# A change to a kernel

A Trainium2 kernel in Tile. Each change is traced through the code before it is run; then its result is given, and at the end why.

## The inputs

From the reference program:

~~~python
D_MODEL = 2048
BATCH = 1
SEQ = 256
DEPTH = 1
HY_WIDTH = D_MODEL // 2
ATT_WIDTH = D_MODEL - HY_WIDTH
HY_ORDER = 2
HY_SHORT = 3
HY_EMB = 33
HY_BANDS = (HY_EMB - 1) // 2
HY_FFN = 64
HY_DIRS = 2
HY_TARGET = 1e-2
HY_FAST_DECAY = 0.3
HY_SLOW_DECAY = 1.5
HEAD_DIM = 128
N_HEADS = ATT_WIDTH // HEAD_DIM
N_KV_HEADS = 2
Q_PER_KV = N_HEADS // N_KV_HEADS
KV_WIDTH = N_KV_HEADS * HEAD_DIM
ROPE_THETA = 10000.0
ROPE_AXIS_DIM = HEAD_DIM // 2
GRID_W = 64
Q_BLOCK = 128
IN_WIDTH = (HY_ORDER + 1) * HY_WIDTH + ATT_WIDTH + 2 * KV_WIDTH
N_EXPERTS = 16
EXPERT_FF = 1536
CAPACITY_FACTOR = 2
NORM_EPS = 1e-6
DN_ALPHA = (2 * DEPTH) ** 0.25
DN_BETA = (8 * DEPTH) ** -0.25
kernel_name = "hymba_hyena_gqa_axial_ec_moe_deepnorm"
~~~

The reference program's inputs, by name, type and shape:

~~~text
x: float32 [1, 256, 2048]
w_in: float32 [2048, 4608]
b_in: float32 [4608]
hy_conv_w: float32 [3, 3072]
hy_conv_b: float32 [3072]
hy_ffn_w1: float32 [33, 64]
hy_ffn_b1: float32 [64]
hy_sin_f1: float32 [64]
hy_ffn_w2: float32 [64, 64]
hy_ffn_b2: float32 [64]
hy_sin_f2: float32 [64]
hy_ffn_w3: float32 [64, 4096]
hy_decay: float32 [2, 2, 1024]
hy_skip: float32 [2, 1024]
q_norm: float32 [128]
k_norm: float32 [128]
g_hy: float32 [1024]
g_attn: float32 [1024]
w_out: float32 [2048, 2048]
ln1_g: float32 [2048]
ln1_b: float32 [2048]
w_router: float32 [2048, 16]
b_router: float32 [16]
w_gate: float32 [16, 2048, 1536]
w_up: float32 [16, 2048, 1536]
w_down: float32 [16, 1536, 2048]
ln2_g: float32 [2048]
ln2_b: float32 [2048]
~~~

## The kernel

This version passes the check below. Parts that the changes do not touch are left out, as marked.

~~~python
import itertools
import math
from contextlib import ExitStack
import numpy as np
import concourse.bass as bass
import concourse.tile as tile
from concourse import mybir
F32 = mybir.dt.float32
FR = mybir.dt.float32r
AF = mybir.ActivationFunctionType
ALU = mybir.AluOpType
AX = mybir.AxisListType
D = 2048
L = 256
KD = D // 128
HW = 1024
NCT = HW // 128
NH = 8
E = 16
FF = 1536
CAP = 32
EPS = 1e-6
ALPHA = 2.0 ** 0.25
SLOT = 3072
OUT_CHUNKS = [(0, 384), (384, 384), (768, 384), (1152, 384), (1536, 256), (1792, 256)]
EG = 2
NU = 24
FIRST = [("b", 0), ("b", 1), ("b", 2), ("b", 3), ("d", 0), ("d", 1), ("d", 2), ("d", 3),
         ("a", 0), ("a", 1), ("a", 2), ("c", 0), ("x", 0), ("c", 1), ("c", 2)]
SECOND = [("b", 0, 1), ("b", 1, 1), ("b", 2, 2), ("d", 0, 2), ("d", 2, 2), ("l", 0, 3), ("l", 3, 3)]
CYCLE = [("b", 0, 4), ("d", 0, 4), ("l", 0, 3), ("l", 3, 3)]
CLOSING = [("b", 0, 4), ("d", 0, 4)] + [("m", z, 1) for z in range(4)] + [("b", z, 1) for z in range(4)] + [
    ("d", z, 1) for z in range(3)]
MAGIC = 12582912.0
KL = OUT_CHUNKS[-1][0] // 128
RA = 3
NSPLIT = 4
AHEAD = 2
FSTEP = 3
ROPE_LAG, SOFT_LAG = 3, 2
WARM, HOT1, HOT2 = 3, 4, 14
PI2 = [6.28125, 0.0019350051879882812, 3.0199159819e-07]
def constants():
    i = np.arange(128)
    tau = i + 0.5
    k = np.stack([i, 255 - i])
    th = 2.0 * math.pi * (k + 0.5) / 512.0
    ang = tau[:, None, None] * th[None]
    cf, sf = np.cos(ang), np.sin(ang)
    l = 2 * i[:, None] + np.arange(2)[None]
    al = l[:, :, None] * th[0][None, None]
    fc, fs = np.cos(al), np.sin(al)
    ic = np.cos(ang).transpose(2, 1, 0) / 256.0
    si = np.sin(ang).transpose(2, 1, 0) / 256.0
    f4 = np.float32
    inv = f4(1.0) / (f4(10000.0) ** (np.arange(0, 64, 2, dtype=f4) / f4(64)))
    tok = np.arange(L)
    rang = np.concatenate([(tok // 64).astype(f4)[:, None] * inv, (tok % 64).astype(f4)[:, None] * inv], 1)
    rc, rs = np.cos(rang), np.sin(rang)
    rc2 = np.concatenate([rc, rc], 1).reshape(2, 128, 128).transpose(1, 0, 2)
    rs2 = np.concatenate([-rs, rs], 1).reshape(2, 128, 128).transpose(1, 0, 2)
    t = np.linspace(0.0, 1.0, L, dtype=f4)
    nt = -t[l]
    mix = [cf, sf, fc, fs, ic, si, nt, rc2, rs2]
    mix = np.concatenate([m.reshape(128, -1).astype(f4) for m in mix], 1)
    w = f4(2.0 * math.pi) * np.arange(L, dtype=f4)[:, None] / f4(L)
    f = np.linspace(1e-4, 15, 16, dtype=f4)[None]
    emb = np.concatenate([t[:, None], np.cos(f * w), -np.sin(f * w)], 1).astype(f4)
    embt = emb[l.T.reshape(-1)].T
    sel = np.zeros((128, 16), f4)
    for g in range(4):
        sel[32 * g + np.arange(16), np.arange(16)] = 1.0
    base = np.concatenate([np.eye(128, dtype=f4), sel, np.tile(np.arange(1, 33, dtype=f4), (128, 1)),
                           np.ones((128, 1), f4), np.full((128, 1), ALPHA, f4)], 1)
    return np.ascontiguousarray(mix), np.ascontiguousarray(embt), np.ascontiguousarray(base)
def plan():
    segs = [(u, 1, home, r) for u, (home, r) in enumerate(FIRST)]
    turns = list(SECOND)
    while len(FIRST) + sum(n for _, _, n in turns + CLOSING) < E * NU:
        turns += CYCLE
    u = len(FIRST)
    for home, r, n in turns + CLOSING:
        segs.append((u, n, home, r))
        u += n
    assert u == E * NU
    return segs
def layout(i):
    c = np.ascontiguousarray
    n = {k: np.asarray(v) for k, v in i.items()}
    x = n["x"].reshape(L, D)
    o = {}
    o["mixc"], embt, o["base"] = constants()
    o["xt"] = c(x.T.reshape(KD, 128, L).transpose(1, 0, 2))
    o["xr"] = c(x.reshape(2, 128, D).transpose(1, 0, 2))
    dei = np.concatenate([np.arange(0, 128, 2), np.arange(1, 128, 2)])
    cols = []
    qo, ko, vo = 3 * HW, 3 * HW + 1024, 3 * HW + 1280
    cols += [ko + dei, ko + 128 + dei, vo + np.arange(128), vo + 128 + np.arange(128)]
    cols += [qo + h * 128 + dei for h in range(NH)]
    qkv = np.concatenate(cols)
    hy = np.concatenate([j * HW + ct * 128 + np.arange(128) for ct in range(NCT) for j in range(3)])
    perm = np.concatenate([hy, qkv])
    w = n["w_in"][:, perm].reshape(2, 8, 128, 12, 384)
# ... lines 104 to 106 left out
    for j in range(3):
        s = slice(j * HW, (j + 1) * HW)
        hp[:, :, 5 * j] = n["b_in"][s].reshape(NCT, 128).T
        for m in range(3):
# ... lines 111 to 140 left out
    o["ws"] = np.concatenate([units[u:u + m].transpose(1, 0, 2).reshape(-1) for u, m, _, _ in plan()])
    o["rows"] = c(np.stack([n["ln1_g"], n["ln1_b"], n["ln2_g"], n["ln2_b"]]).reshape(1, 4 * D))
    return o
ORDER = ["mixc", "base", "xt", "xr", "win", "bqkv", "par", "nrm", "ffn", "emb", "w3", "dec", "wo",
         "ws", "rows"]
def body(tc, a, out, upto=None):
    nc = tc.nc
    V, S, G, T, Q = nc.vector, nc.scalar, nc.gpsimd, nc.tensor, nc.sync
    main = ExitStack()
    def bcast(ap, n, off=0):
        return bass.AP(tensor=ap.tensor, offset=ap.offset + off, ap=[[0, 128], [1, n]])
    per = main.enter_context(tc.tile_pool(name="per", bufs=1, side="left"))
    s0, s1 = ExitStack(), ExitStack()
    ring_a = s0.enter_context(tc.tile_pool(name="ra", bufs=RA, side="left"))
    s1b = ExitStack()
    pb = s1b.enter_context(tc.tile_pool(name="pb", bufs=1, side="left"))
    s1a = ExitStack()
    pa = s1a.enter_context(tc.tile_pool(name="pa", bufs=1, side="left"))
    s1h = ExitStack()
    wk = s1h.enter_context(tc.tile_pool(name="wk", bufs=2, side="right"))
    psum = main.enter_context(tc.tile_pool(name="psum", bufs=2, space=bass.MemoryType.PSUM))
    def slot():
        return ring_a.tile([128, SLOT], F32, name="w", tag="w")
    homes = {}
    segs = plan()
    holds = {u + z: k for k, (u, m, _, _) in enumerate(segs) for z in range(m)}
    held = {}
    def source(u, m, c0, cn):
        ws = a["ws"]
        return bass.AP(tensor=ws.tensor, offset=ws.offset + u * 128 * SLOT + c0, ap=[[m * SLOT, 128], [1, cn]])
    def fetch(k):
        u, m, home, r = segs[k]
        if home == "l" and "l" not in homes:
            s0.close()
            homes["l"] = s1.enter_context(tc.tile_pool(name="rl", bufs=1, side="left")).tile(
                [128, 6 * SLOT], F32, name="wl")
        if home == "m" and "m" not in homes:
            s1.close()
            homes["m"] = main.enter_context(tc.tile_pool(name="rm", bufs=1, side="left"))
        if home in ("a", "c", "m"):
            p = ring_a if home == "a" else homes[home]
            w = p.tile([128, SLOT], F32, name="w", tag="w", bufs=4 if home == "m" else None)
        elif home == "x":
            w = homes["x"]
        else:
            w = homes[home][:, r * SLOT:(r + m) * SLOT]
        for z in range(m):
            held[u + z] = w[:, z * SLOT:(z + 1) * SLOT]
        if u + m == E * NU:
            for z in range(2):
                h = SLOT // 2
                Q.dma_start(w[:, z * h:(z + 1) * h], source(u, m, z * h, h))
        else:
            Q.dma_start(w[:, :m * SLOT], source(u, m, 0, m * SLOT))
    def weights(e, z, s):
        u = (e * 3 + z) * 8 + s
        if u not in held:
            fetch(holds[u])
        return held.pop(u)
    def bank(shape, tag="m"):
        return psum.tile(shape, F32, name=tag, tag=tag, bufs=4 if tag == "m" else 2)
    def big(dt=F32):
        return per.tile([128, 4096], dt, name="big", tag="big", bufs=2)
    base = per.tile([128, 178], F32, name="base")
    par = per.tile([128, 456], F32, name="par")
    ident = base[:, 0:128]
    sel = base[:, 128:144]
    iota = base[:, 144:176]
    ones = base[:, 176:177]
    alpha = base[:, 177:178]
    g1, b1 = par[:, 0:16], par[:, 16:32]
    wr = par[:, 32:288].rearrange("p (k e) -> p k e", e=E)
    br = par[:, 288:304]
    g_att = par[:, 304:312]
    hp = par[:, 312:456].rearrange("p (c n) -> p c n", n=18)
    mh = per.tile([128, 8], F32, name="mh")
    V.memset(mh, -0.5)
    nb = per.tile([128, 2, 2], F32, name="nb")
    G.memset(nb, 1.0)
    def rsqrt(o, v, shape):
        G.tensor_tensor(o, v, mh[:, 0:1].to_broadcast(shape) if len(shape) == 2 else
                        mh[:, None, 0:1].to_broadcast(shape), op=ALU.pow)
    warm = wk.tile([128, 512], F32, name="warm", tag="dc", bufs=1)
    G.memset(warm, 0.0)
    pw = bank([128, 512])
    for _ in range(WARM):
        T.matmul(pw, warm[:, :128], warm, start=True, stop=True)
    emb = wk.tile([33, 320], F32, name="emb", tag="w3", bufs=2)
    ffn = wk.tile([128, 68], F32, name="ffn", bufs=1)
    pre = wk.tile([128, 8], F32, name="pre", tag="y", bufs=1)
    V.memset(pre, 0.0)
    S.activation(pre, pre, AF.Sin)
    xh = big(FR).rearrange("p (k t) -> p k t", t=L)
    xl = big(FR).rearrange("p (k t) -> p k t", t=L)
    wt = {}
    def load_win(i):
        wt[i] = []
        for h in range(2):
            t = slot()
            Q.dma_start(t, a["win"][i, h])
            wt[i].append(t)
    def xload(k, n, tag, bufs):
        s = wk.tile([128, 256 * n], F32, name="xs", tag=tag, bufs=bufs)
        Q.dma_start(s, a["xt"][:, k:k + n, :].rearrange("p k t -> p (k t)"))
        dh = xh[:, k:k + n, :].rearrange("p k t -> p (k t)")
        S.activation(dh, s, AF.Copy)
        V.tensor_tensor(xl[:, k:k + n, :].rearrange("p k t -> p (k t)"), s, dh.bitcast(F32), op=ALU.subtract)
    def split(src, n):
        h = pb.tile([128, 768], FR, name="sh", bufs=NSPLIT)
        l = pb.tile([128, 768], FR, name="sl", bufs=NSPLIT)
        S.activation(h[:, :n], src, AF.Copy)
        V.tensor_tensor(l[:, :n], src, h[:, :n].bitcast(F32), op=ALU.subtract)
        return h, l
    w0 = [slot()]
    def wpart(h, q, n):
        Q.dma_start(w0[h][:, q * 768:(q + n) * 768], a["win"][0, h, :, q * 768:(q + n) * 768])
    for u, (tag, bufs) in enumerate([("t1", 1), ("t2", 1), ("gt", 2), ("gt", 2), ("pm", 1), ("t1", 1), ("t2", 1), ("gt", 2)]):
        if u == 4:
            w0.append(slot())
        xload(2 * u, 2, tag, bufs)
        wpart(u // 4, u % 4, 1)
# ... lines 262 to 266 left out
    def wnext(q, n):
        Q.dma_start(w1[0][:, q * 768:(q + n) * 768], a["win"][1, 0, :, q * 768:(q + n) * 768])
    wnext(0, 1)
    Q.dma_start(par, a["par"])
    wnext(1, 1)
    Q.dma_start(base, a["base"])
    mixc = wk.tile([128, 1538], F32, name="mixc", bufs=1)
    Q.dma_start(mixc, a["mixc"][:, 0:1538])
# ... lines 275 to 277 left out
    CF, SF, FC, FS, IC, IS = [tab(n) for n in range(6)]
    NT = mixc[:, 1536:1538]
    h2 = wk.tile([128, 2, 128], FR, name="h2", bufs=1)
    def sine(dst, ps, b, f, n):
        t = wk.tile([128, n], F32, name="sa", tag="hw", bufs=2)
        r = wk.tile([128, n], F32, name="sb", tag="hw", bufs=2)
        for i, p in enumerate(ps):
            V.tensor_scalar(t[:, i * 128:(i + 1) * 128], p, b, f, op0=ALU.add, op1=ALU.mult)
        V.tensor_scalar(r, t, 1.0 / (2.0 * math.pi), MAGIC, op0=ALU.mult, op1=ALU.add)
        V.tensor_scalar(r, r, -MAGIC, None, op0=ALU.add)
        for cst in PI2:
            V.scalar_tensor_tensor(t, r, -cst, t, op0=ALU.mult, op1=ALU.add)
        V.tensor_scalar(t, t, 3.1415925, -3.1415925, op0=ALU.min, op1=ALU.max)
        S.activation(dst, t, AF.Sin)
    def filter_mlp():
        p1 = bank([128, 128])
        for z in range(2):
            T.matmul(p1[64 * z:64 * z + 64, :], emb[:, 256:320], emb[:, 128 * z:128 * z + 128], start=True, stop=True)
        h1 = wk.tile([128, 128], F32, name="h1", tag="dc", bufs=1)
        sine(h1, [p1], ffn[:, 64:65], ffn[:, 65:66], 128)
# ... lines 298 to 301 left out
        for z in range(2):
            zs = slice(64 * z, 64 * z + 64)
            for q in range(2):
                T.matmul(p2[z][64 * q:64 * q + 64, :], ffn[zs, 0:64], h1[zs, :], start=True, stop=True)
        hf = wk.tile([128, 256], F32, name="hf", tag="sqy", bufs=1)
        sine(hf, p2, ffn[:, 66:67], ffn[:, 67:68], 256)
        hr = h2.rearrange("p z l -> p (z l)")
        S.activation(hr, hf, AF.Copy)
        V.tensor_tensor(hr[64:128], hf[64:128], hr[64:128].bitcast(F32), op=ALU.subtract)
        yield
        yield
    tabs = pa.tile([128, 2, 2, 2, 128], F32, name="tabs")
    def rope_tables():
        rcs = wk.tile([128, 2, 2, 128], F32, name="rcs", tag="t2", bufs=1)
        Q.dma_start(rcs.rearrange("p z a b -> p (z a b)"), a["mixc"][:, 1538:2050])
        nrm = wk.tile([128, 512], F32, name="nrm", tag="w3", bufs=2)
        Q.dma_start(nrm, bcast(a["nrm"], 512))
        for m in range(2):
            for z, tb_ in enumerate((rcs[:, 0], rcs[:, 1])):
                gsl = nrm[:, (2 * m + z) * 128:(2 * m + z + 1) * 128]
                G.tensor_tensor(tabs[:, m, z], tb_, gsl[:, None, :].to_broadcast([128, 2, 128]), op=ALU.mult)
    mxh = [p.tile([128, KD // 2, L], FR, name="mxh") for p in (pa, pb)]
    mxl = [p.tile([128, KD // 2, L], FR, name="mxl") for p in (pa, pb)]
    sqa = pa.tile([128, L], F32, name="sqa")
    sqh = pa.tile([128, L], F32, name="sqh")
    rr = per.tile([128, 2, 2], F32, name="rr")
    kT = pa.tile([128, 2, L], F32, name="kT")
    vt = pa.tile([128, 2, 2, 128], F32, name="vt")
    rsq = pa.tile([128, 2, NH], F32, name="rsq")
    nrsq = pa.tile([128, 2, NH], F32, name="nrsq")
    qts = {}
    def units(srcs, n, per_unit, mm):
        todo = [(t, u) for t in srcs for u in range(per_unit)]
        parts = {}
        def prep(i):
            if i < len(todo):
                t, u = todo[i]
                parts[i] = split(t[:, u * n:(u + 1) * n], n)
        for i in range(AHEAD):
            prep(i)
        for i in range(len(todo)):
            prep(i + AHEAD)
            mm(i, *parts.pop(i))
            yield
    def qkv_proj(i, box):
        ts = wt.pop(NCT + i)
        ps = [bank([128, 512], f"ip{t}") for t in range(2)]
        box.extend(ps)
        def mm(kp, h, l):
            for kk in range(2):
                k = 2 * kp + kk
                c = slice(kk * 384, (kk + 1) * 384)
                for t in range(2):
                    ts_ = slice(t * 128, (t + 1) * 128)
                    o = ps[t][:, :384]
                    T.matmul(o, xh[:, k, ts_], h[:, c], start=k == 0, stop=False)
                    T.matmul(o, xl[:, k, ts_], h[:, c], start=False, stop=False)
                    T.matmul(o, xh[:, k, ts_], l[:, c], start=False, stop=k == KD - 1)
        yield from units(ts, 768, 4, mm)
    def qkv_post(i, ps):
        bq = pa.tile([128, 384], F32, name="bq", bufs=1)
        Q.dma_start(bq, bcast(a["bqkv"], 384, i * 384))
        raw = pa.tile([128, 2, 3, 128], F32, name="raw", bufs=1)
        for t in range(2):
            if i < 2:
                vs = slice(256, 384) if i == 0 else slice(0, 128)
                V.tensor_tensor(vt[:, t, i, :], ps[t][:, vs], bq[:, vs], op=ALU.add)
            qs = slice(0, 256) if i == 0 else slice(128, 384) if i == 1 else slice(0, 384)
            n = (qs.stop - qs.start) // 128
            V.tensor_tensor(raw[:, t, :n].rearrange("p h d -> p (h d)"), ps[t][:, qs], bq[:, qs], op=ALU.add)
        ss = pa.tile([128, 2, 3], F32, name="ss", bufs=2)
        for t in range(2):
            for j in range(n):
                jk = pa.tile([128, 128], F32, name="jk", bufs=1)
                S.activation(jk, raw[:, t, j], AF.Square, accum_out=ss[:, t, j:j + 1])
        r = pa.tile([128, 2, 3], F32, name="r", bufs=2)
# ... lines 378 to 386 left out
        for t in range(2):
            ta = pa.tile([128, 3, 128], F32, name="ta", bufs=2)
            tb = pa.tile([128, 3, 128], F32, name="tb", bufs=1)
# ... lines 390 to 403 left out
        for j in range(n):
# ... lines 405 to 409 left out
            else:
                dst = pa.tile([128, L], F32, name="qT", bufs=3)
# ... lines 412 to 423 left out
    def attend(h):
# ... lines 425 to 429 left out
        st = pa.tile([128, 2, 4], F32, name="st", bufs=2)
        V.tensor_reduce(st[:, :, 0], ps, axis=AX.X, op=ALU.max)
        V.tensor_tensor(st[:, :, 1], st[:, :, 0], nrsq[:, :, h], op=ALU.mult)
        p = pa.tile([128, 2, L], F32, name="p", bufs=2)
# ... lines 434 to 441 left out
        pt = bank([128, 2, L])
# ... lines 443 to 445 left out
        pT = pa.tile([128, 2, L], F32, name="pT", bufs=1)
        S.activation(pT, pt, AF.Copy)
        yield True
        po = bank([128, L])
# ... lines 450 to 456 left out
        else:
            sq = pa.tile([128, L], F32, name="sq", bufs=1)
            S.activation(sq, po, AF.Square)
            G.tensor_tensor(sqa, sqa, sq, op=ALU.add)
    def filters(ct):
        gt = wk.tile([128, 2, 2, 2, 128], F32, name="gt", bufs=2)
        gts[ct] = gt
        w3 = wk.tile([128, 512], F32, name="w3", bufs=2)
        Q.dma_start(w3, a["w3"][ct])
        dc = wk.tile([128, 512], F32, name="dc", bufs=1)
        Q.dma_start(dc, bcast(a["dec"], 512, ct * 512))
        S.activation(dc, dc, AF.Abs)
        wh = wk.tile([128, 512], FR, name="wh", tag="hw", bufs=2)
        wl = wk.tile([128, 512], FR, name="wl", tag="hw", bufs=2)
# ... lines 471 to 473 left out
        G.tensor_tensor(wl, w3, wh.bitcast(F32), op=ALU.subtract)
        yield
        pm = wk.tile([128, 2, 2, L], F32, name="pm", bufs=1)
# ... lines 477 to 480 left out
        for z in range(2):
            hw = wk.tile([128, 512], F32, name="hw", bufs=2)
# ... lines 483 to 488 left out
        for z, tb_ in enumerate((FC, FS)):
# ... lines 490 to 494 left out
            ev = wk.tile([128, 2, 128], F32, name="ev", bufs=1)
# ... lines 496 to 503 left out
    def conv(u, cti, o, dcol, y):
        cs = wk.tile([128, 2, 128], F32, name="cs", bufs=2)
# ... lines 506 to 508 left out
        pt = bank([128, 2, 128])
        for z in range(2):
            T.transpose(pt[:, z, :], cs[:, z, :], ident)
        ct = wk.tile([128, 2, 128], F32, name="cst", bufs=2)
# ... lines 513 to 520 left out
        t1 = wk.tile([128, 2, 2, 128], F32, name="t1", bufs=1)
        t2 = wk.tile([128, 2, 2, 128], F32, name="t2", bufs=1)
# ... lines 523 to 541 left out
        def mm(kp, h, l):
            for kk in range(2):
                k = 2 * kp + kk
                for j in range(3):
                    c = slice(kk * 384 + j * 128, kk * 384 + (j + 1) * 128)
                    o = os_[j]
                    T.matmul(o, h[:, c], xh[:, k, :], start=k == 0 and j != 1, stop=False, skip_group_check=True)
                    T.matmul(o, h[:, c], xl[:, k, :], start=False, stop=False, skip_group_check=True)
                    T.matmul(o, l[:, c], xh[:, k, :], start=False, stop=k == KD - 1, skip_group_check=True)
        yield from units(ts, 768, 4, mm)
    def hy_mix(ct, os_):
        us = []
        for j in range(3):
            pd = wk.tile([128, L + 2], F32, name="pd", bufs=2)
# ... lines 556 to 558 left out
            u = wk.tile([128, L], F32, name=f"u{j}", bufs=2)
# ... lines 560 to 563 left out
        y = wk.tile([128, L], F32, name="y", bufs=1)
        yield from conv(us[0], ct, 0, hp[:, ct, 15:16], y)
        V.tensor_tensor(us[1], us[1], y, op=ALU.mult)
        y = wk.tile([128, L], F32, name="y", bufs=1)
        yield from conv(us[1], ct, 1, hp[:, ct, 16:17], y)
        V.tensor_tensor(us[2], us[2], y, op=ALU.mult)
# ... lines 570 to 575 left out
        else:
            sq = wk.tile([128, L], F32, name="sqy", bufs=1)
            G.tensor_tensor(sq, y, y, op=ALU.mult)
            G.tensor_tensor(sqh, sqh, sq, op=ALU.add)
    def token_rms(sq, z):
        pr = bank([128, 2])
        for t in range(2):
            T.matmul(pr[:, t:t + 1], sq[:, t * 128:(t + 1) * 128], ones, start=True, stop=True)
        V.tensor_scalar(rr[:, z], pr, 1.0 / HW, EPS, op0=ALU.mult, op1=ALU.add)
        rsqrt(rr[:, z], rr[:, z], [128, 2])
    gts, done = {}, set()
    side = []
    def tick():
        for g in list(side):
            if next(g, True):
                side.remove(g)
    def first_filters():
        yield
        yield from filter_mlp()
        yield from filters(0)
    for i in range(NCT + 4):
# ... lines 597 to 610 left out
        if i == NCT:
            s1h.close()
            homes["b"] = main.enter_context(tc.tile_pool(name="rb", bufs=1, side="right")).tile(
# ... lines 614 to 620 left out
    gb_ = pa.tile([128, KD, E], F32, name="gb_", tag="raw", bufs=1)
    V.tensor_tensor(gb_, wr, b1[:, :, None].to_broadcast([128, KD, E]), op=ALU.mult)
    gw = wr
    V.tensor_tensor(gw, wr, g1[:, :, None].to_broadcast([128, KD, E]), op=ALU.mult)
    gs = pb.tile([128, 2, E], F32, name="gs")
    V.tensor_reduce(gs[:, 0, :], gw.rearrange("p k e -> p e k"), axis=AX.X, op=ALU.add)
    V.tensor_reduce(gs[:, 1, :], gb_.rearrange("p k e -> p e k"), axis=AX.X, op=ALU.add)
    rb = per.tile([128, 2, E], F32, name="rb")
    def router_consts():
        pc = bank([128, 2, E])
        T.matmul(pc.rearrange("p z e -> p (z e)"), ones.to_broadcast([128, 128]), gs.rearrange("p z e -> p (z e)"),
                 start=True, stop=True)
        V.tensor_copy(rb[:, 0, :], pc[:, 0, :])
        V.tensor_tensor(rb[:, 1, :], pc[:, 1, :], br, op=ALU.add)
    bs = per.tile([128, 2, 8, 6], F32, name="bs")
    pls = []
    def out_proj(half, c0, cn, ps):
        t_ = slot()
        Q.dma_start(t_[:, :8 * cn], a["wo"][half, :, 8 * c0:8 * (c0 + cn)])
        def mm(kp, h, l):
            for kk in range(2):
                k = 2 * kp + kk
                c = slice(kk * cn, (kk + 1) * cn)
                first, last = kp + kk == 0, kp == 3 and kk == 1
                for t in range(2):
                    ts_ = slice(t * 128, (t + 1) * 128)
                    o = ps[t][:, :cn]
                    T.matmul(o, mxh[half][:, k, ts_], h[:, c], start=first, stop=False)
                    T.matmul(o, mxl[half][:, k, ts_], h[:, c], start=False, stop=False)
                    T.matmul(o, mxh[half][:, k, ts_], l[:, c], start=False, stop=last)
        yield from units([t_], 2 * cn, 4, mm)
    def route_chunk(c0, cn):
        for k in range(c0 // 128, (c0 + cn) // 128):
            pt = bank([128, L])
# ... lines 655 to 670 left out
    def route_fold():
        lt = spare[:, 3]
        S.activation(lt, pls[0], AF.Copy)
        yield
        pls.append(bank([128, 2, E]))
        for t in range(2):
            T.matmul(pls[1][:, t, :], lt[:, t * 128:(t + 1) * 128], sel, start=t == 0, stop=False,
                     skip_group_check=True)
    for half in (0, 1):
        for ci, (c0, cn) in enumerate(OUT_CHUNKS):
            if half == 1 and ci == 0:
# ... lines 682 to 685 left out
                homes["d"] = main.enter_context(tc.tile_pool(name="rd", bufs=1, side="right")).tile(
# ... lines 687 to 696 left out
            if half == 0 and ci == 3:
                room = big()
                spare = room[:, SLOT:].rearrange("p (n t) -> p n t", t=L)
                homes["x"] = room[:, :SLOT]
                fetch(12)
            for t in range(2):
                rs_ = res[:, t, c0:c0 + cn]
                V.scalar_tensor_tensor(rs_, ps[t][:, :cn], rr[:, half, t:t + 1], rs_, op0=ALU.mult, op1=ALU.add)
            if half == 1:
                while side:
                    tick()
                side.append(route_chunk(c0, cn) if ci < len(OUT_CHUNKS) - 2 else itertools.chain(
                    route_chunk(c0, cn), route_fold() if ci < len(OUT_CHUNKS) - 1 else ()))
                for q in range(c0 // 256, (c0 + cn) // 256):
                    for t in range(2):
                        V.bn_stats(bs[:, t, q, :], res[:, t, q * 256:(q + 1) * 256])
    while side:
        tick()
    s1b.close()
    pm_ = main.enter_context(tc.tile_pool(name="pm", bufs=1, side="right"))
    homes["c"] = s0.enter_context(tc.tile_pool(name="rc", bufs=3, side="left"))
    def moments(bs, pre=None):
        mv = per.tile([128, 6, 2], F32, name="mv", bufs=2)
        for t in range(2):
            V.bn_aggr(mv[:, 0:2, t], bs[:, t])
        V.tensor_scalar(mv[:, 2], mv[:, 1], EPS, None, op0=ALU.add)
        G.tensor_tensor(mv[:, 3], mv[:, 2], mh[:, 0:2], op=ALU.pow)
        if pre:
            pre(mv)
        V.scalar_tensor_tensor(mv[:, 4], mv[:, 0], -1.0, mv[:, 3], op0=ALU.mult, op1=ALU.mult)
        return mv
    pg = pls[1]
    xn = res
    aff = per.tile([128, 2, E], F32, name="aff")
    def center(mv):
        V.tensor_scalar(mv[:, 5], mv[:, 0], -1.0, None, op0=ALU.mult)
        for t in range(2):
            V.scalar_tensor_tensor(aff[:, t], rb[:, 0], mv[:, 5, t:t + 1], pg[:, t], op0=ALU.mult, op1=ALU.add)
    mv = moments(bs, center)
    for t in range(2):
        V.scalar_tensor_tensor(aff[:, t], aff[:, t], mv[:, 3, t:t + 1], rb[:, 1], op0=ALU.mult, op1=ALU.add)
    sm = per.tile([128, 2, 3], F32, name="sm")
    V.tensor_reduce(sm[:, :, 0], aff, axis=AX.X, op=ALU.max)
    V.tensor_tensor(aff, aff, sm[:, :, 0:1].to_broadcast([128, 2, E]), op=ALU.subtract)
    S.activation(aff, aff, AF.Exp)
    V.tensor_reduce(sm[:, :, 1], aff, axis=AX.X, op=ALU.add)
    V.reciprocal(sm[:, :, 2], sm[:, :, 1])
    V.tensor_tensor(aff, aff, sm[:, :, 2:3].to_broadcast([128, 2, E]), op=ALU.mult)
    for q in range(4):
        for t in range(2):
            cs = slice(q * 512, (q + 1) * 512)
            S.activation(xn[:, t, cs], res[:, t, cs], AF.Identity, bias=mv[:, 4, t:t + 1], scale=mv[:, 3, t:t + 1])
    hot = bank([128, 512], "ip0")
    def warm_up(n, src):
        for _ in range(n):
            T.matmul(hot[:, :256], ident, src, start=True, stop=True)
    warm_up(HOT1, spare[:, (KD - 1) % 3])
    pf = bank([E, L])
    for t in range(2):
        T.transpose(pf[:, t * 128:(t + 1) * 128], aff[:, t, :], ident)
    at = pm_.tile([E, L], F32, name="at", tag="h")
    gtm = pm_.tile([E, L], F32, name="gtm", tag="g4")
    eqm = pm_.tile([E, L], F32, name="eqm", tag="hT")
    cg = pm_.tile([E, L], F32, name="cg", tag="xg")
    ce = pm_.tile([E, L], F32, name="ce", tag="sc", bufs=2)
    m8 = pm_.tile([E, 32], F32, name="m8")
    nq = pm_.tile([E, 1], F32, name="nq")
# ... lines 764 to 771 left out
    V.tensor_tensor_scan(cg, gtm, gtm, 0.0, op0=ALU.add, op1=ALU.bypass)
    V.tensor_tensor_scan(ce, eqm, eqm, nq[:, 0:1], op0=ALU.add, op1=ALU.bypass)
    G.tensor_tensor(cg, cg, gtm, op=ALU.mult)
    V.tensor_tensor(ce, ce, eqm, op=ALU.mult)
    warm_up(HOT2, par[:, :256])
    psl = bank([128, 2, E])
    for t in range(2):
        ts_ = slice(t * 128, (t + 1) * 128)
        T.matmul(psl[:, t, :], cg[:, ts_], ident[:E, :E], start=True, stop=False)
        T.matmul(psl[:, t, :], ce[:, ts_], ident[:E, :E], start=False, stop=True)
    slt = pm_.tile([128, 2, E], F32, name="slt")
    ohs = {}
    def onehot(g, src):
        oh = ohs[g] = pm_.tile([128, 2, EG, CAP], F32, name="oh", bufs=2)
        for t in range(2):
            V.tensor_tensor(oh[:, t], iota[:, None, :].to_broadcast([128, EG, CAP]),
                            src[:, t, EG * g:EG * (g + 1), None].to_broadcast([128, EG, CAP]), op=ALU.is_equal)
    onehot(0, psl)
    V.tensor_copy(slt, psl)
    xgs = {}
    gb = None
    n_exp = E if upto is None else int(upto)
    def gather(g, k):
        if k == 0:
            if g:
                onehot(g, slt)
            xgs[g] = pm_.tile([128, KD, EG * CAP], F32, name="xg", tag="xg")
        xg = xgs[g]
        pt = bank([128, EG * CAP])
        for t in range(2):
            T.matmul(pt, xn[:, t, k * 128:(k + 1) * 128],
                     ohs[g][:, t].rearrange("p e c -> p (e c)"), start=t == 0, stop=t == 1)
        if k % 2:
            S.activation(xg[:, k, :], pt, AF.Identity, bias=b1[:, k:k + 1], scale=g1[:, k:k + 1])
        else:
            V.tensor_scalar(xg[:, k, :], pt, g1[:, k:k + 1], b1[:, k:k + 1], op0=ALU.mult, op1=ALU.add)
    def row_tiles(r0):
        rows = pm_.tile([128, 1024], F32, name="rows")
        for z in range(4):
            S.dma_start(rows[32 * z:32 * z + 1, :1024], a["rows"][:, r0 * D + z * 1024:r0 * D + (z + 1) * 1024])
        def chunk(z, q, tag="m"):
            p = bank([128, 512], tag)
            p0 = 64 * z + 32 * (q // 2)
            T.matmul(p, alpha[p0:p0 + 1, :].to_broadcast([1, 128]), rows[p0:p0 + 1, q % 2 * 512:q % 2 * 512 + 512], start=True, stop=True,
                     tile_position=(p0, 0))
            return p
        return chunk
    accs = []
    def init_acc():
        acc = big().rearrange("p (t d) -> p t d", t=2)
        accs.append(acc)
        chunk = row_tiles(0)
        for q in range(4):
            cs = slice(q * 512, (q + 1) * 512)
            p = chunk(0, q)
            for t in range(2):
                V.tensor_tensor(acc[:, t, cs], xn[:, t, cs], p, op=ALU.mult)
            p = chunk(1, q)
            for t in range(2):
                V.tensor_tensor(acc[:, t, cs], acc[:, t, cs], p, op=ALU.add)
    def proj(e, z, tag, step=None):
        xg = xgs[e // EG]
        c0 = (e % EG) * CAP
        p = bank([128, 512], tag)
        for s in range(8):
            w = weights(e, z, s)
            if step:
                step(s)
            for kk in range(2):
                k = 2 * s + kk
                for j in range(4):
                    T.matmul(p[32 * j:32 * j + 32, :384], xg[:, k, c0:c0 + CAP],
                             w[:, kk * FF + j * 384:kk * FF + (j + 1) * 384], start=k == 0, stop=k == KD - 1)
        return p[:, :384]
    def expert(e):
        step = None
        if e == 0:
            for k in range(2):
                gather(0, k)
            def step(s):
                for k in (2 * s + 2, 2 * s + 3):
                    if k < KD:
                        gather(0, k)
        pg_ = proj(e, 0, "ip0", step)
        h = pm_.tile([128, 384], F32, name="h")
        S.activation(h, pg_, AF.Silu)
        pu_ = proj(e, 1, "ip1")
        V.tensor_tensor(h, h, pu_, op=ALU.mult)
        g4 = pm_.tile([128, 2, 4, CAP], F32, name="g4", bufs=1)
        pt = bank([128, L])
        for t in range(2):
            V.tensor_scalar(g4[:, t], ohs[e // EG][:, t, e % EG, None, :].to_broadcast([128, 4, CAP]), aff[:, t, e:e + 1], None,
                            op0=ALU.mult)
            T.transpose(pt[:, t * 128:(t + 1) * 128], g4[:, t].rearrange("p q c -> p (q c)"), ident)
        sc = pm_.tile([128, L], F32, name="sc", bufs=2)
        S.activation(sc, pt, AF.Copy)
        if e == 0:
            init_acc()
        pt = bank([128, 3, 128])
        for c in range(3):
            T.transpose(pt[:, c, :], h[:, c * 128:(c + 1) * 128], ident)
        hT = pm_.tile([128, 3, 128], F32, name="hT")
        S.activation(hT, pt, AF.Copy)
        acc = accs[0]
        last = e == n_exp - 1
        if last:
            rw.append(homes["m"].tile([128, D], FR, name="rw", bufs=1))
            S.activation(rw[0][0:34], st[0:34], AF.Copy)
            V.tensor_tensor(rw[0][32:34], st[32:34], rw[0][32:34].bitcast(F32), op=ALU.subtract)
        for n in range(8):
            w = weights(e, 2, n)
            pieces = [(0, 128), (128, 256)] if last and n == 7 else [(0, 256)]
            for a0, a1 in pieces:
                wp = w[:, 12 * a0:12 * a1].rearrange("p (b c) -> p b c", b=12)
                py = bank([128, L])[:, :a1 - a0]
                for c in range(3):
                    for j in range(4):
                        T.matmul(py[32 * j:32 * j + 32, :], hT[:, c, 32 * j:32 * j + 32], wp[:, 3 * j + c, :],
                                 start=c == 0, stop=c == 2)
                ys = pm_.tile([128, L], F32, name="ys", bufs=2)[:, :a1 - a0]
                S.activation(ys, py, AF.Copy)
                po = bank([128, 2, L])[:, :, :a1 - a0]
                ds_ = slice(n * 256 + a0, n * 256 + a1)
                for t in range(2):
                    T.matmul(po[:, t, :], sc[:, t * 128:(t + 1) * 128], ys, start=True, stop=True)
                V.tensor_tensor(acc[:, :, ds_], acc[:, :, ds_], po, op=ALU.add)
                if last:
                    for t in range(2):
                        V.bn_stats(bs2[:, t, n + (a0 > 0), :], acc[:, t, ds_])
                    if a1 < 256 or n < 7:
                        V.tensor_tensor(acc[:, :, ds_], acc[:, :, ds_], gb[:, None, ds_].to_broadcast([128, 2, a1 - a0]),
                                        op=ALU.mult)
            if e % EG == EG - 1 and e + 1 < E:
                for k in (2 * n, 2 * n + 1):
                    gather(e // EG + 1, k)
    rw = []
    for e in range(n_exp):
        if e == n_exp - 1:
            room = big().rearrange("p (z d) -> p z d", d=D)
            st, gb = room[:, 0], room[:, 1]
            G.memset(st, 0.0)
            for p0, r0, rn in ((0, 2, 2), (2, 2, 1), (32, 2, 2)):
                Q.dma_start(st[p0:p0 + rn, :], a["rows"].rearrange("o (r d) -> (o r) d", d=D)[r0:r0 + rn, :])
            for q in range(4):
                p = bank([128, 512])
                T.matmul(p, ident[0:2, 0:1].to_broadcast([2, 128]), st[0:2, q * 512:(q + 1) * 512], start=True, stop=True)
                S.activation(gb[:, q * 512:(q + 1) * 512], p, AF.Copy)
            nb = pm_.tile([128, 2, 34], F32, name="nb", tag="oh", bufs=2)
            V.memset(nb, 0.0)
            V.memset(nb[:, :, 1:34:32], 1.0)
            bs2 = pm_.tile([128, 2, 9, 6], F32, name="bs2")
        expert(e)
    acc = accs[0]
    mv = moments(bs2)
    V.tensor_tensor(acc[:, :, D - 128:], acc[:, :, D - 128:], gb[:, None, D - 128:].to_broadcast([128, 2, 128]),
                    op=ALU.mult)
    nh = pm_.tile([128, 2], FR, name="nh")
    V.tensor_copy(nh, mv[:, 4])
    V.tensor_copy(nb[:, :, 0:33:32], nh.bitcast(F32)[:, :, None].to_broadcast([128, 2, 2]))
    V.tensor_tensor(nb[:, :, 2], mv[:, 4], nh.bitcast(F32), op=ALU.subtract)
    lead = pm_.tile([34, 2, 128], FR, name="lead2", tag="h")
    pt = bank([34, 2, 128], "ip1")
    for t in range(2):
        T.transpose(pt[:, t, :], nb[:, t, :], ident)
    V.tensor_copy(lead, pt)
    for t in range(2):
        for q in range(4):
            cs = slice(q * 512, (q + 1) * 512)
            p = bank([128, 512])
            T.matmul(p, lead[:, t, :], rw[0][0:34, cs], start=True, stop=True)
            V.scalar_tensor_tensor(acc[:, t, cs], acc[:, t, cs], mv[:, 3, t:t + 1], p, op0=ALU.mult, op1=ALU.add)
            Q.dma_start(out.rearrange("b (t p) d -> p (b t) d", p=128)[:, t, cs], acc[:, t, cs])
    main.close()
def _close(*st):
    for s in st:
        s.close()
def kernel(**inputs):
    import concourse.bacc as _bacc
    from concourse.bass_utils import run_bass_kernel_spmd as _run
    lay = layout(inputs)
    nc = _bacc.Bacc("TRN2", target_bir_lowering=False, num_devices=1, dynamic_dma_scratch_size=1024)
    arrays, aps = {}, {}
    for name in ORDER:
        v = lay[name]
        arrays[f"in_{name}_dram"] = v
        aps[name] = nc.dram_tensor(f"in_{name}_dram", v.shape, mybir.dt.from_np(v.dtype), kind="ExternalInput").ap()
    out = nc.dram_tensor("out_0_dram", (1, L, D), F32, kind="ExternalOutput").ap()
    with tile.TileContext(nc) as tc:
        body(tc, aps, out)
    r = _run(nc, [arrays], core_ids=[0])
    return r.results[0]["out_0_dram"]
~~~

## The check

Each version is built for the chip and then run in the instruction-level simulator with its race detector on. The run must end, and the outputs must be finite and agree with the reference within bounds. A version can fail by a data race, a semaphore race, a deadlock, NaN or inf, wrong values, a read of memory that it has not written, or a refusal by the build. The simulator fills memory that was never written with NaN and refuses most reads of bytes that still belong to an earlier tile. Tile gives a tile its slot at its first write; tiles of one tag take their slots in the order in which the code first writes them, while other ready work may be reordered; a deadlock over slots is found when the kernel is built.

## Change 1, to the kernel above

~~~diff
--- before.py
+++ after.py
@@ -7,6 +7,7 @@
 from concourse import mybir
 F32 = mybir.dt.float32
 FR = mybir.dt.float32r
+U32 = mybir.dt.uint32
 AF = mybir.ActivationFunctionType
 ALU = mybir.AluOpType
 AX = mybir.AxisListType
@@ -71,7 +72,9 @@
     for g in range(4):
         sel[32 * g + np.arange(16), np.arange(16)] = 1.0
     base = np.concatenate([np.eye(128, dtype=f4), sel, np.tile(np.arange(1, 33, dtype=f4), (128, 1)),
-                           np.ones((128, 1), f4), np.full((128, 1), ALPHA, f4)], 1)
+                           np.ones((128, 1), f4), np.full((128, 1), ALPHA, f4), np.tile(np.eye(32, dtype=f4), (4, 4)),
+                           4 * i[:, None].astype(f4), 4 * (i[:, None] + 128).astype(f4),
+                           (i[:, None] // 32).astype(f4)], 1)
     return np.ascontiguousarray(mix), np.ascontiguousarray(embt), np.ascontiguousarray(base)
 def plan():
     segs = [(u, 1, home, r) for u, (home, r) in enumerate(FIRST)]
@@ -164,7 +167,7 @@
     homes = {}
     segs = plan()
     holds = {u + z: k for k, (u, m, _, _) in enumerate(segs) for z in range(m)}
-    held = {}
+    held, queued = {}, []
     def source(u, m, c0, cn):
         ws = a["ws"]
         return bass.AP(tensor=ws.tensor, offset=ws.offset + u * 128 * SLOT + c0, ap=[[m * SLOT, 128], [1, cn]])
@@ -189,7 +192,7 @@
         if u + m == E * NU:
             for z in range(2):
                 h = SLOT // 2
-                Q.dma_start(w[:, z * h:(z + 1) * h], source(u, m, z * h, h))
+                queued.append(Q.dma_start(w[:, z * h:(z + 1) * h], source(u, m, z * h, h)).ins)
         else:
             Q.dma_start(w[:, :m * SLOT], source(u, m, 0, m * SLOT))
     def weights(e, z, s):
@@ -201,13 +204,15 @@
         return psum.tile(shape, F32, name=tag, tag=tag, bufs=4 if tag == "m" else 2)
     def big(dt=F32):
         return per.tile([128, 4096], dt, name="big", tag="big", bufs=2)
-    base = per.tile([128, 178], F32, name="base")
+    base = per.tile([128, 309], F32, name="base")
     par = per.tile([128, 456], F32, name="par")
     ident = base[:, 0:128]
     sel = base[:, 128:144]
     iota = base[:, 144:176]
     ones = base[:, 176:177]
     alpha = base[:, 177:178]
+    fold = base[:, 178:306]
+    rowno, quarter = base[:, 306:308], base[:, 308:309]
     g1, b1 = par[:, 0:16], par[:, 16:32]
     wr = par[:, 32:288].rearrange("p (k e) -> p k e", e=E)
     br = par[:, 288:304]
@@ -857,14 +862,16 @@
         S.activation(h, pg_, AF.Silu)
         pu_ = proj(e, 1, "ip1")
         V.tensor_tensor(h, h, pu_, op=ALU.mult)
-        g4 = pm_.tile([128, 2, 4, CAP], F32, name="g4", bufs=1)
-        pt = bank([128, L])
-        for t in range(2):
-            V.tensor_scalar(g4[:, t], ohs[e // EG][:, t, e % EG, None, :].to_broadcast([128, 4, CAP]), aff[:, t, e:e + 1], None,
-                            op0=ALU.mult)
-            T.transpose(pt[:, t * 128:(t + 1) * 128], g4[:, t].rearrange("p q c -> p (q c)"), ident)
-        sc = pm_.tile([128, L], F32, name="sc", bufs=2)
-        S.activation(sc, pt, AF.Copy)
+        last = e == n_exp - 1
+        if not last:
+            g4 = pm_.tile([128, 2, 4, CAP], F32, name="g4", bufs=1)
+            pt = bank([128, L])
+            for t in range(2):
+                V.tensor_scalar(g4[:, t], ohs[e // EG][:, t, e % EG, None, :].to_broadcast([128, 4, CAP]), aff[:, t, e:e + 1],
+                                None, op0=ALU.mult)
+                T.transpose(pt[:, t * 128:(t + 1) * 128], g4[:, t].rearrange("p q c -> p (q c)"), ident)
+            sc = pm_.tile([128, L], F32, name="sc", bufs=2)
+            S.activation(sc, pt, AF.Copy)
         if e == 0:
             init_acc()
         pt = bank([128, 3, 128])
@@ -873,11 +880,20 @@
         hT = pm_.tile([128, 3, 128], F32, name="hT")
         S.activation(hT, pt, AF.Copy)
         acc = accs[0]
-        last = e == n_exp - 1
-        if last:
-            rw.append(homes["m"].tile([128, D], FR, name="rw", bufs=1))
-            S.activation(rw[0][0:34], st[0:34], AF.Copy)
-            V.tensor_tensor(rw[0][32:34], st[32:34], rw[0][32:34].bitcast(F32), op=ALU.subtract)
+        waiting = []
+        def place():
+            n, a0, a1, ys = waiting.pop()
+            if last:
+                q = n // 2
+                c0 = n % 2 * 256
+                T.matmul(rest.pc[32 * q:32 * q + 32, c0 + a0:c0 + a1], fold[:, 0:32], ys, start=False, stop=a1 == 256,
+                         skip_group_check=True)
+                return
+            po = bank([128, 2, L])
+            ds_ = slice(n * 256, (n + 1) * 256)
+            for t in range(2):
+                T.matmul(po[:, t, :], sc[:, t * 128:(t + 1) * 128], ys, start=True, stop=True)
+            V.tensor_tensor(acc[:, :, ds_], acc[:, :, ds_], po, op=ALU.add)
         for n in range(8):
             w = weights(e, 2, n)
             pieces = [(0, 128), (128, 256)] if last and n == 7 else [(0, 256)]
@@ -888,59 +904,104 @@
                     for j in range(4):
                         T.matmul(py[32 * j:32 * j + 32, :], hT[:, c, 32 * j:32 * j + 32], wp[:, 3 * j + c, :],
                                  start=c == 0, stop=c == 2)
+                if waiting:
+                    place()
                 ys = pm_.tile([128, L], F32, name="ys", bufs=2)[:, :a1 - a0]
-                S.activation(ys, py, AF.Copy)
-                po = bank([128, 2, L])[:, :, :a1 - a0]
-                ds_ = slice(n * 256 + a0, n * 256 + a1)
-                for t in range(2):
-                    T.matmul(po[:, t, :], sc[:, t * 128:(t + 1) * 128], ys, start=True, stop=True)
-                V.tensor_tensor(acc[:, :, ds_], acc[:, :, ds_], po, op=ALU.add)
                 if last:
-                    for t in range(2):
-                        V.bn_stats(bs2[:, t, n + (a0 > 0), :], acc[:, t, ds_])
-                    if a1 < 256 or n < 7:
-                        V.tensor_tensor(acc[:, :, ds_], acc[:, :, ds_], gb[:, None, ds_].to_broadcast([128, 2, a1 - a0]),
-                                        op=ALU.mult)
+                    S.activation(ys, py, AF.Copy, scale=rest.gate)
+                else:
+                    S.activation(ys, py, AF.Copy)
+                waiting.append((n, a0, a1, ys))
             if e % EG == EG - 1 and e + 1 < E:
                 for k in (2 * n, 2 * n + 1):
                     gather(e // EG + 1, k)
-    rw = []
+        place()
+    class rest:
+        pc = gate = idx = gw = None
+    def settle(e):
+        acc = accs[0]
+        oh = ohs[e // EG]
+        room = big().rearrange("p (z d) -> p z d", d=D)
+        st, gb = room[:, 0], room[:, 1]
+        Q.dma_start(st[0:2, :], a["rows"].rearrange("o (r d) -> (o r) d", d=D)[2:4, :])
+        for q in range(4):
+            p = bank([128, 512])
+            T.matmul(p, ident[0:2, 0:1].to_broadcast([2, 128]), st[0:2, q * 512:(q + 1) * 512], start=True, stop=True)
+            S.activation(gb[:, q * 512:(q + 1) * 512], p, AF.Copy)
+        rest.gw = pm_.tile([128, 2, 512], F32, name="gq", tag="rows")
+        for z in range(2):
+            p = bank([128, 512])
+            for q in range(4):
+                T.matmul(p[32 * q:32 * q + 32, :], ident[0:2, z:z + 1].to_broadcast([2, 32]),
+                         st[0:2, q * 512:(q + 1) * 512], start=True, stop=True)
+            S.activation(rest.gw[:, z], p, AF.Copy)
+        oh4 = pm_.tile([128, 2, 4, CAP], F32, name="oh4", tag="sc", bufs=2)
+        tg = pm_.tile([128, 2, 2], F32, name="tg")
+        V.tensor_copy(tg[:, :, 0], rowno)
+        V.tensor_copy(tg[:, :, 1], aff[:, :, e])
+        pi = bank([128, 2])
+        for t in range(2):
+            V.tensor_copy(oh4[:, t], oh[:, t, e % EG, None, :].to_broadcast([128, 4, CAP]))
+            T.matmul(pi, oh4[:, t].rearrange("p q c -> p (q c)"), tg[:, t], start=t == 0, stop=t == 1)
+        rest.gate = pm_.tile([128, 1], F32, name="gate")
+        V.tensor_copy(rest.gate, pi[:, 1:2])
+        rest.idx = pm_.tile([128, 1], U32, name="idx")
+        V.tensor_tensor(rest.idx, pi[:, 0:1], quarter, op=ALU.add)
+        rest.pc = bank([128, 512], "ip0")
+        for t in range(2):
+            for q in range(4):
+                T.matmul(rest.pc[32 * q:32 * q + 32, :], oh[:, t, e % EG, :], acc[:, t, q * 512:(q + 1) * 512],
+                         start=t == 0, stop=False, skip_group_check=True)
+        for n in range(8):
+            ds_ = slice(n * 256, (n + 1) * 256)
+            for t in range(2):
+                V.bn_stats(bs[:, t, n, :], acc[:, t, ds_])
+        for n in range(4):
+            ds_ = slice(n * 512, (n + 1) * 512)
+            V.tensor_tensor(acc[:, :, ds_], acc[:, :, ds_], gb[:, None, ds_].to_broadcast([128, 2, 512]), op=ALU.mult)
+        mv = moments(bs)
+        nb = pm_.tile([128, 2, 2], F32, name="nb2")
+        V.memset(nb[:, :, 1], 1.0)
+        V.tensor_copy(nb[:, :, 0], mv[:, 4])
+        lead = pm_.tile([2, 2, 128], F32, name="lead2", tag="g4")
+        pt = bank([2, 2, 128])
+        for t in range(2):
+            T.transpose(pt[:, t, :], nb[:, t, :], ident)
+        V.tensor_copy(lead, pt)
+        for t in range(2):
+            for q in range(4):
+                cs = slice(q * 512, (q + 1) * 512)
+                p = bank([128, 512])
+                T.matmul(p, lead[:, t, :], st[0:2, cs], start=True, stop=True)
+                V.scalar_tensor_tensor(acc[:, t, cs], acc[:, t, cs], mv[:, 3, t:t + 1], p, op0=ALU.mult, op1=ALU.add)
     for e in range(n_exp):
         if e == n_exp - 1:
-            room = big().rearrange("p (z d) -> p z d", d=D)
-            st, gb = room[:, 0], room[:, 1]
-            G.memset(st, 0.0)
-            for p0, r0, rn in ((0, 2, 2), (2, 2, 1), (32, 2, 2)):
-                Q.dma_start(st[p0:p0 + rn, :], a["rows"].rearrange("o (r d) -> (o r) d", d=D)[r0:r0 + rn, :])
-            for q in range(4):
-                p = bank([128, 512])
-                T.matmul(p, ident[0:2, 0:1].to_broadcast([2, 128]), st[0:2, q * 512:(q + 1) * 512], start=True, stop=True)
-                S.activation(gb[:, q * 512:(q + 1) * 512], p, AF.Copy)
-            nb = pm_.tile([128, 2, 34], F32, name="nb", tag="oh", bufs=2)
-            V.memset(nb, 0.0)
-            V.memset(nb[:, :, 1:34:32], 1.0)
-            bs2 = pm_.tile([128, 2, 9, 6], F32, name="bs2")
+            settle(e)
         expert(e)
-    acc = accs[0]
-    mv = moments(bs2)
-    V.tensor_tensor(acc[:, :, D - 128:], acc[:, :, D - 128:], gb[:, None, D - 128:].to_broadcast([128, 2, 128]),
-                    op=ALU.mult)
-    nh = pm_.tile([128, 2], FR, name="nh")
-    V.tensor_copy(nh, mv[:, 4])
-    V.tensor_copy(nb[:, :, 0:33:32], nh.bitcast(F32)[:, :, None].to_broadcast([128, 2, 2]))
-    V.tensor_tensor(nb[:, :, 2], mv[:, 4], nh.bitcast(F32), op=ALU.subtract)
-    lead = pm_.tile([34, 2, 128], FR, name="lead2", tag="h")
-    pt = bank([34, 2, 128], "ip1")
-    for t in range(2):
-        T.transpose(pt[:, t, :], nb[:, t, :], ident)
-    V.tensor_copy(lead, pt)
-    for t in range(2):
-        for q in range(4):
-            cs = slice(q * 512, (q + 1) * 512)
-            p = bank([128, 512])
-            T.matmul(p, lead[:, t, :], rw[0][0:34, cs], start=True, stop=True)
-            V.scalar_tensor_tensor(acc[:, t, cs], acc[:, t, cs], mv[:, 3, t:t + 1], p, op0=ALU.mult, op1=ALU.add)
-            Q.dma_start(out.rearrange("b (t p) d -> p (b t) d", p=128)[:, t, cs], acc[:, t, cs])
+    full = []
+    with tc.issue_after(queued[-1]):
+        for t in range(2):
+            full.append(Q.dma_start(out.rearrange("b (t p) d -> p (b t) d", p=128)[:, t, :], accs[0][:, t, :]).ins)
+    pc = rest.pc
+    s3 = pm_.tile([128, 2, 6], F32, name="s3")
+    V.bn_stats(s3[:, 0], pc[:, :384])
+    V.bn_stats(s3[:, 1], pc[:, 384:])
+    ps3 = bank([128, 4, 12], "ip1")
+    for q in range(4):
+        T.matmul(ps3[:, q, :], fold[32 * q:32 * q + 32, :], s3[32 * q:32 * q + 32].rearrange("p a b -> p (a b)"),
+                 start=True, stop=True, tile_position=(32 * q, 0))
+    mc = pm_.tile([128, 4], F32, name="mc")
+    V.bn_aggr(mc[:, 0:2], ps3.rearrange("p q (a b) -> p (q a) b", b=6))
+    V.tensor_scalar(mc[:, 2:3], mc[:, 1:2], EPS, None, op0=ALU.add)
+    G.tensor_tensor(mc[:, 3:4], mc[:, 2:3], mh[:, 0:1], op=ALU.pow)
+    yc = pm_.tile([128, 512], F32, name="yc", tag="xg")
+    V.scalar_tensor_tensor(yc, pc, mc[:, 0:1], rest.gw[:, 0], op0=ALU.subtract, op1=ALU.mult)
+    V.scalar_tensor_tensor(yc, yc, mc[:, 3:4], rest.gw[:, 1], op0=ALU.mult, op1=ALU.add)
+    put = G.indirect_dma_start(out.rearrange("b l (q d) -> (b l q) d", d=512),
+                               bass.IndirectOffsetOnAxis(ap=rest.idx, axis=0), yc, None)
+    for ins in full:
+        tc.add_manual_dep(put.ins, ins.name, mybir.DependencyInfo(mybir.DependencyClass.Sync, mybir.DependencyReason.DATA),
+                          reason="rows of all tokens land first")
     main.close()
 def _close(*st):
     for s in st:
~~~

### Trace

1. Hunks in order.
- `U32` is added, used by `rest.idx`.
- `constants`: `base` gains a tiled `eye(32)` block, two row-number columns and `i // 32`.
- `held, queued`: a Python list; the two last-segment weight DMAs on `Q` go into it.
- `base` tile 178 → 309 columns; new slices `fold`, `rowno`, `quarter`.
- `expert`: `g4`, `sc` (tag "sc") and one "m" bank are skipped for the last expert.
- `rw` is removed; `place()` delays the scatter by one piece; for the last expert it accumulates into `rest.pc`.
- `ys` copy takes `scale=rest.gate`; `bs2` statistics go.
- `settle(e)`: tags "big", "rows", "sc", "g4", PSUM "m" and "ip0"; tiles `tg`, `gate`, `idx`, `nb2`; rewrites `bs` and `acc`.
- Tail: two DMAs of `acc`, `s3`, `ps3` ("ip1"), `mc`, `yc` (tag "xg"), an indirect scatter, manual dependencies.

2. `base` width. 128 + 16 + 32 + 1 + 1 = 178; plus 128 + 1 + 1 + 1 = 309. `fold` is 178:306, `rowno` 306:308, `quarter` 308. One `Q.dma_start(base, a["base"])` fills all of it. The growth is 524 bytes a partition.

3. `queued`. The condition is `u + m == E * NU` = 384, met by the last segment `("d", 2, 1)`, unit 383 = (15·3 + 2)·8 + 7. It is fetched in `expert(15)` at n = 7, so `queued[-1]` exists before the tail.

4. `place()` for e < 15. At n = 0 `waiting` is empty; `ys`(0) is written. At n = 1 `py`(1) is made, `place()` pops piece 0, then `ys`(1) takes the second slot. At n = 2 `place()` reads `ys`(1); `ys`(2) needs the slot of `ys`(0), whose reader was traced one trip earlier. After n = 7 the final `place()` handles piece 7. All eight 256-column ranges of `acc` are added once. "m" banks: `py`, `po` and two `gather` banks, each read before the next `bank()` call, so four slots suffice.

5. Slots in `settle(15)`.
- "big": `acc` holds one slot; `room` takes the other as in the old block, and `st` rows 0:2 come from the DMA before any read. The removed `G.memset(st, 0.0)` served rows above 2, which are no longer read.
- "rows": `rows` was last read in `init_acc` at e = 0; `gq` is 4096 bytes, the same size.
- "sc": `oh4` takes the slot of `sc`(13), long read.
- "g4": `lead` follows `g4`(14), read by its transposes.
- "ip0", two slots: `rest.pc` holds one until the tail; `pg_`(15) takes the other, freed after the Silu of expert 14. Does anything need a third? No further "ip0" tile is made.
- "xg": `yc` waits for `proj(15, 1)`, which does not depend on it.
No slot cycle arises.

6. `rest.gw`. For each z four matmuls write `p[32q:32q+32]` from partitions 0:2: one row tile, four column tiles, disjoint quadrants. `gw[32q+c, z]` is gain (z = 0) or bias (z = 1), columns 512q onward. All 128 partitions are written before `S.activation` reads them.

7. Gate and index. `tg[:, t]` holds 4·(128t + p) and `aff[:, t, 15]`. `pi[32q+c]` sums over both t to 4·token and the gate of slot c. Adding `quarter` gives 4·token + q; token 255, q = 3 gives 1023, the last row of the 1024-row view of `out`. The values are exact in fp32. Uniqueness rests on each slot holding one token; lines 764 to 771 that set this are left out. The add has one PSUM input, which is legal.

8. Written-bits of `rest.pc`. At t = 0 each q starts its own quadrant and writes all 512 columns, so every bit is set; t = 1 adds. The later `place()` matmuls carry no start: n = 0 adds into quadrant 0, columns 0:256; n = 3 quadrant 1, 256:512; n = 7 quadrant 3, 256:384 then 384:512. Column 512q + c0 equals 256n each time. `fold[:, 0:32]` has a one at [32j + c, c], so it sums the four j-partials of `ys` for slot c. `pg_`(15) starts its groups in the other live "ip0" tile, a different bank, and leaves these bits alone. The values agree with the old scatter.

9. In-place `acc`. The `rest.pc` matmuls and `bn_stats` read `acc` before `acc *= gb` in trace order, and Tile orders that write after those reads. The result is acc·g·rstd + (−mean·rstd)·g + b, from `lead` rows (`mv[:, 4]`, 1) against `st[0:2]`; both columns of `nb` are written first. `bs` is fully rewritten, 2 × 8 entries.

10. `ps3`. The tile is `bank([128, 4, 12], "ip1")`, 48 fp32 columns, 192 bytes, one bank. The loop by hand:
- q = 0: `fold[0:32]`, `tile_position=(0, 0)`, output partitions 0 to 127, columns 0:12.
- q = 1: row tile 32, partitions 0 to 127, columns 12:24.
- q = 2: row tile 64, columns 24:36.
- q = 3: row tile 96, columns 36:48.
`fold[32q:32q+32, :]` is [32, 128], so each output spans all four quadrants of the same bank. Are these four writes kept apart in time? They are neighbours on TensorE, all ready once the second `bn_stats` into `s3` ends; Tile gives two TensorE instructions queue order only, so no data dependency puts a wait between them. The Trainium skill, "TensorE: Matmul & The Clock Gate", states that matmuls in distinct row groups run concurrently, a few nanoseconds apart. The Trainium skill, "PSUM — Partial Sum Buffer", states that different row tiles may not use one bank at the same time, that software must synchronise them, and that such writes into one bank and quadrant raise a collision at four or more fp32 columns; here there are 12. By contrast `chunk` in `row_tiles` gives each row-tile matmul its own `bank`. No printed line separates the four: a PSUM bank conflict.

11. After `ps3`. The arithmetic would hold: eight statistics groups cover 4 × (384 + 128) = 2048 columns. `yc` = ((pc − mean)·g)·rstd + b, with SBUF operands all from partition 0.

12. Scatter. `put` overwrites rows of `out` that the two `full` DMAs write from another queue. The Trainium skill, "DMA: Bandwidth & Descriptors", says only the completion semaphore orders DMAs. The `add_manual_dep` Sync edges aim at that; whether the argument order makes `put` the waiter is builder behaviour not settled by the printed lines. A wrong direction would surface after step 10 or as a build cycle. Whether 128 indices fit `dynamic_dma_scratch_size=1024` is likewise open.

13. Ranking. Steps 2 to 9 close. The `ps3` conflict follows from the printed loop, with nothing ordering the row tiles, and comes before the scatter in execution. A build refusal over the indirect DMA or manual edge is possible but unshown. The forecast is a data race in the form of a PSUM bank conflict on `ps3`.

Verdict before the run: it fails with a data race (chance of passing: 13 in 100).

### Result

The version failed with a data race.

~~~text
PsumBankConflict: PSUM bank conflict (core 0): PE WRITE(ip1_10284) and the earlier PE WRITE(ip1_10284) both use PSUM bank 6, partitions 0-31, and nothing orders them: the earlier instruction is PE instruction #6730 and engine PE is only synchronized with PE instructions through #6729. PSUM collision: two Tensor Engine matmuls from different row tiles (stationary operands at SBUF partitions 0 and 32, tiling mode 32x128) write the same PSUM bank quadrant (partitions 0-127 and 0-127) without ordering. The PE array runs different row tiles of one tiling mode concurrently; on trn2 this is NRT error 1004 (PSUM_COLLISION) at 4 or more fp32 columns per matmul and silently wrong sums at 1-2 columns.
Prior Instruction I-10285 :  PE Matmult wait:S[DVE_49]>=919 out=[dt.float32@ip1_10284_set:[[48, 128], [1, 12]]] in=[dt.float32@s3_10281_set:[[12, 32], [1, 12]], dt.float32@base_73_set+178:[[309, 32], [1, 128]]] start_tensor_calc=True stop_tensor_calc=True tile_size=(32, 128) tile_position=(0, 0) 
Current Instruction I-10286 :  PE Matmult out=[dt.float32@ip1_10284_set+12:[[48, 128], [1, 12]]] in=[dt.float32@s3_10281_set+384:[[12, 32], [1, 12]], dt.float32@base_73_set+10066:[[309, 32], [1, 128]]] start_tensor_calc=True stop_tensor_calc=True tile_size=(32, 128) tile_position=(32, 0) 
~~~

## Trying a fix

Step 10 found it: the message's `ip1_10284` is `ps3`, and I-10285 and I-10286 are its q = 0 and q = 1 matmuls, row tiles 0 and 32 in bank 6. Each row tile needs its own bank, with the statistics collected in SBUF for `bn_aggr`.

~~~diff
--- before.py
+++ after.py
@@ -987,8 +987,10 @@
     V.bn_stats(s3[:, 0], pc[:, :384])
     V.bn_stats(s3[:, 1], pc[:, 384:])
-    ps3 = bank([128, 4, 12], "ip1")
+    ps3 = pm_.tile([128, 4, 12], F32, name="ps3", tag="h")
     for q in range(4):
-        T.matmul(ps3[:, q, :], fold[32 * q:32 * q + 32, :], s3[32 * q:32 * q + 32].rearrange("p a b -> p (a b)"),
+        p = bank([128, 12])
+        T.matmul(p, fold[32 * q:32 * q + 32, :], s3[32 * q:32 * q + 32].rearrange("p a b -> p (a b)"),
                  start=True, stop=True, tile_position=(32 * q, 0))
+        V.tensor_copy(ps3[:, q, :], p)
     mc = pm_.tile([128, 4], F32, name="mc")
     V.bn_aggr(mc[:, 0:2], ps3.rearrange("p q (a b) -> p (q a) b", b=6))
~~~

Four "m" tiles put the four row tiles in separate banks; a reused slot waits for its last reader. `ps3` takes the slot of `h`(15), whose transposes end earlier, so SBUF does not grow: 192 bytes fit in 1536. The copies fill all 48 columns before `bn_aggr`. What the first fault may hide is the scatter after the `full` DMAs, whose manual edges have not yet been shown to order it. A pass is likely. Chance of passing: 82 in 100.

The patched version passed the check.

The run confirms that with four "m" tiles the bank conflict is gone and that no second fault showed; the patched version was not run on a chip. The patch cures the fault: no two row tiles write one bank unordered any more. It gives up only the direct read of `ps3` from PSUM, adding four copies. "Each row tile needs its own bank" is too strong, since ordering the four matmuls in one bank would also do.

## Why change 1 failed

The rule that decides the case is on the PSUM page cited at step 10, and the message repeats it: different row tiles may not use one bank at once, and software must order them. Before the change, every matmul of the tail took its operands from partition 0, and `chunk`, which also uses `tile_position`, took a fresh `bank` for each matmul.

The fault is real on a chip: for 12 fp32 columns per matmul both the PSUM page and the message give a collision error (not run on a chip).

The trace in hindsight. Step 10 decided it, with the right cause. Step 4 holds one false statement: not every "m" bank is read before the next `bank()` call, since `place()` can make `po` while `py` still awaits its `S.activation` copy; two banks are then live, and the conclusion that four slots suffice stands. Step 12's doubts, the direction of `add_manual_dep` and `dynamic_dma_scratch_size=1024`, are settled for the build and the simulator: the patched version keeps the scatter unchanged, and neither a cycle nor a race was reported; on a chip they are not run. Step 7's index uniqueness rested on left-out lines; step 5's claim on the "big" slot rested partly on the left-out allocation of `res`. The trace named no second fault, and the run showed none.

To carry over. Where a change adds matmuls from different row tiles with no wait between them, check whether their outputs share a PSUM bank and quadrant; disjoint columns do not separate them. Give each row tile its own PSUM tile and gather the results in SBUF, order the matmuls with a wait, or use one full-height matmul on a masked operand.
